# A change to a kernel

A Trainium2 kernel in Tile. Each change is traced through the code before it is run; then its result is given, and at the end why.

## The inputs

From the reference program:

~~~python
D_MODEL = 1024
BATCH = 1
SEQ = 1024
DEPTH = 2
N_EVEN = (DEPTH + 1) // 2
N_ODD = DEPTH // 2
HGRN_DIM = D_MODEL // 2
HGRN_HEAD_DIM = 128
HGRN_HEADS = HGRN_DIM // HGRN_HEAD_DIM
HGRN_CHUNK = 64
S5_DIM = D_MODEL - HGRN_DIM
S5_GROUP = 16
S5_GROUPS = S5_DIM // S5_GROUP
S5_STATE = 64
S5_DT_MIN = 1e-3
S5_DT_MAX = 1e-1
EVEN_IN = 4 * HGRN_DIM + S5_DIM
MLA_HEADS = 8
MLA_Q_RANK = 384
MLA_KV_RANK = 256
MLA_NOPE = 128
MLA_ROPE = 64
MLA_V = 128
MLA_QK = MLA_NOPE + MLA_ROPE
ODD_IN = MLA_Q_RANK + MLA_KV_RANK + MLA_ROPE
ROPE_THETA = 10000.0
Q_BLOCK = 128
D_FF = 2816
CONV_W = 3
EPS = 1e-6
kernel_name = "hybrid_hgrn2_s5_mla_convffn"
~~~

The reference program's inputs, by name, type and shape:

~~~text
x: float32 [1, 1024, 1024]
positions: int32 [1, 1024]
norm_mix_g: float32 [2, 1024]
norm_ffn_g: float32 [2, 1024]
final_norm_g: float32 [1024]
even_w_in: float32 [1, 1024, 2560]
hgrn_lb_logits: float32 [2, 512]
hgrn_norm_g: float32 [1, 512]
s5_a_re: float32 [1, 32, 64]
s5_a_im: float32 [1, 32, 64]
s5_log_dt: float32 [1, 32]
s5_b_re: float32 [1, 32, 64, 16]
s5_b_im: float32 [1, 32, 64, 16]
s5_c_re: float32 [1, 32, 16, 64]
s5_c_im: float32 [1, 32, 16, 64]
s5_d: float32 [1, 512]
s5_w_glu: float32 [1, 512, 512]
s5_b_glu: float32 [1, 512]
even_w_out: float32 [1, 1024, 1024]
odd_w_in: float32 [1, 1024, 704]
mla_q_norm_g: float32 [1, 384]
mla_w_uq: float32 [1, 384, 1536]
mla_kv_norm_g: float32 [1, 256]
mla_w_ukv: float32 [1, 256, 2048]
odd_w_out: float32 [1, 1024, 1024]
ffn_w_in: float32 [2, 1024, 5632]
ffn_conv_w: float32 [2, 3, 2816]
ffn_conv_b: float32 [2, 2816]
ffn_w_out: float32 [2, 2816, 1024]
~~~

## The kernel

This version passes the check below. Parts that the changes do not touch are left out, as marked.

~~~python
import math
from contextlib import ExitStack, contextmanager
import numpy as np
import concourse.bacc as bacc
import concourse.bass as bass
import concourse.tile as tile
from concourse import mybir
from concourse.bass_utils import run_bass_kernel_spmd
from concourse.masks import make_identity
F32 = mybir.dt.float32
F32R = mybir.dt.float32r
BF16 = mybir.dt.bfloat16
I32 = mybir.dt.int32
# ... lines 14 to 16 left out
P = 128
D = 1024
S = 1024
HALF = 512
KD = D // P
TB = HALF // P
FF = 2816
NF = FF // P
EPS = 1e-6
HG = 512
HEADS = 4
S5C = 8
NCH = S // S5C
GROUPS, STATE, GH = 32, 64, 16
GB = 4
QR, KVR, ROPE, NOPE, VD, MH = 384, 256, 64, 128, 128, 8
# ... lines 33 to 40 stand in the diff
TWO_PI_MID = float(np.float32(2 * math.pi - TWO_PI_HI))
TWO_PI_LO = float(np.float32(2 * math.pi - TWO_PI_HI - TWO_PI_MID))
ROUND = 12582912.0
class Trunk:
    def __init__(self, ctx, tc, a, out):
        self.ctx, self.tc, self.nc, self.a, self.out = ctx, tc, tc.nc, a, out
        pool = lambda **k: ctx.enter_context(tc.tile_pool(reuse_waits="tile", **k))
        self.const = pool(name="const", bufs=1)
        self.big = pool(name="big", bufs=7)
        self.small = pool(name="small", bufs=2)
        self.w = pool(name="weights", bufs=1)
        self.ps = pool(name="ps", bufs=1, space=bass.MemoryType.PSUM)
        self.constants()
    @contextmanager
    def weights(self, raw=0, bufs=0, size=1024):
        with self.tc.tile_pool(name="w", bufs=1, reuse_waits="tile") as w:
            base = lambda tag, n: [(self.w, f"{tag}{i}", 1024) for i in range(n)]
# ... lines 58 to 65 stand in the diff
        ring = self.wrings[tag]
        pool, slot, size = ring[0][ring[1] % len(ring[0])]
        ring[1] += 1
        return pool.tile([P, size], dtype, tag=slot, name=tag, bufs=1)
    def psum(self, **banks):
        self.rings, b = {}, 0
        for tag, n in banks.items():
            self.rings[tag] = [list(range(b, b + n)), 0]
            b += n
        assert b <= 8
    def slot(self, tag, shape, dtype=F32, name="slot"):
        bufs = {"h": 2, "hn": 2, "g": 3}[tag]
        return self.big.tile(shape, dtype, tag=tag, name=name, bufs=bufs)
    def bank(self, name="bank", tag="mm"):
        ring = self.rings[tag]
        b = ring[0][ring[1] % len(ring[0])]
        ring[1] += 1
        return self.ps.tile([P, HALF], F32, tag=f"b{b}", name=name, bufs=1)
    def constants(self):
# ... lines 85 to 99 stand in the diff
            nc.scalar.activation(hi, src, AF.Copy)
            nc.vector.tensor_tensor(out=lo, in0=src, in1=hi.bitcast(F32), op=ALU.subtract)
        else:
            if isinstance(scale, float):
                nc.scalar.activation(hi, src, AF.Copy, scale=scale)
            else:
                nc.scalar.activation(hi, src, AF.Identity, scale=scale)
            nc.vector.scalar_tensor_tensor(
                out=lo, in0=src, scalar=scale, in1=hi.bitcast(F32), op0=ALU.mult, op1=ALU.subtract
            )
    def weight(self, src):
        nc = self.nc
        if len(src.shape) == 4:
            _, k, h, c = src.shape
            n = h * c
            view = lambda t: t[:, : k * n].rearrange("p (k h c) -> p k h c", k=k, h=h)
        else:
            _, k, n = src.shape
            view = lambda t: t[:, : k * n].rearrange("p (k n) -> p k n", k=k)
        raw, hi, lo = self.wtile("raw", F32), self.wtile("whi", F32R), self.wtile("wlo", F32R)
        if len(src.shape) == 4:
            for i in range(k):
                nc.sync.dma_start(out=view(raw)[:, i], in_=src[:, i])
        else:
            nc.sync.dma_start(out=view(raw), in_=src)
        self.split(hi[:, : k * n], lo[:, : k * n], raw[:, : k * n])
        v = lambda t: t[:, : k * n].rearrange("p (k n) -> p k n", k=k)
        return v(hi), v(lo)
    def mm3(self, out, l, r, start, stop):
        mm = self.nc.tensor.matmul
        mm(out, l[0], r[0], start=start, stop=False)
        mm(out, l[0], r[1], start=False, stop=False)
# ... lines 132 to 152 stand in the diff
        self.nc.sync.dma_start(out=t, in_=row.to_broadcast([P, D]))
        return t
    def norm_rows(self, h, g, batch=4, tags=("hn", "hn")):
        nc = self.nc
        hi = self.slot(tags[0], [P, KD, HALF], F32R, name="hn_hi")
# ... lines 158 to 170 stand in the diff
                for q in range(2):
                    ps = self.bank(name="tps", tag="t")
                    for k in range(4):
                        nc.tensor.transpose(
                            ps[:, k * P:(k + 1) * P], xn[:, (4 * q + k) * P:(4 * q + k + 1) * P], self.ident
                        )
                    dst = lambda x: x[:, 4 * q:4 * q + 4, t * P:(t + 1) * P]
                    self.split(dst(hi), dst(lo), ps.rearrange("p (k n) -> p k n", k=4))
        return hi, lo
    def exp(self, dst, x, pool, tag):
        V = self.nc.vector
        n = list(x.shape)
# ... lines 183 to 185 left out
        V.tensor_scalar(out=r, in0=x, scalar1=-88.0, scalar2=88.7, op0=ALU.max, op1=ALU.min)
        V.tensor_scalar(out=k, in0=r, scalar1=1.0 / math.log(2.0), scalar2=ROUND, op0=ALU.mult, op1=ALU.add)
        V.tensor_scalar(out=k, in0=k, scalar1=ROUND, scalar2=None, op0=ALU.subtract)
# ... lines 189 to 191 left out
        V.tensor_scalar(out=dst, in0=r, scalar1=1.0 / 5040.0, scalar2=None, op0=ALU.mult)
        for c in (1 / 720.0, 1 / 120.0, 1 / 24.0, 1 / 6.0, 0.5, 1.0):
            V.scalar_tensor_tensor(out=dst, in0=dst, scalar=c, in1=r, op0=ALU.add, op1=ALU.mult)
        V.tensor_scalar(out=k, in0=k, scalar1=127.0, scalar2=8388608.0, op0=ALU.add, op1=ALU.mult)
        V.tensor_copy(i, k)
        V.scalar_tensor_tensor(out=dst, in0=dst, scalar=1.0, in1=i.bitcast(F32), op0=ALU.add, op1=ALU.mult)
    def cmul(self, outr, outi, ar, ai, br, bi, t):
        V = self.nc.vector
        V.tensor_tensor(out=outr, in0=ar, in1=br, op=ALU.mult)
        V.tensor_tensor(out=t, in0=ai, in1=bi, op=ALU.mult)
        V.tensor_tensor(out=outr, in0=outr, in1=t, op=ALU.subtract)
        V.tensor_tensor(out=outi, in0=ar, in1=bi, op=ALU.mult)
        V.tensor_tensor(out=t, in0=ai, in1=br, op=ALU.mult)
        V.tensor_tensor(out=outi, in0=outi, in1=t, op=ALU.add)
    def turn_rows(self, src, rows, cols, name):
        ps = self.bank(name=name, tag="t")
        self.nc.tensor.transpose(ps[:cols, :rows], src, self.ident[:rows, :rows])
        return ps[:cols, :rows]
    def s5_setup(self, sp, setup_pool):
        nc, a = self.nc, self.a
        V = nc.vector
        G, H = GROUPS, GH
# ... lines 214 to 224 left out
        with setup_pool() as tp:
            tmp = lambda shape, name: tp.tile(shape, F32, name=name, bufs=1)
            cols = {}
# ... lines 228 to 320 left out
    def s5_prep(self, sp, st, b, u_dram):
        nc = self.nc
        V, G = nc.vector, nc.gpsimd
        gs = slice(GB * b, GB * (b + 1))
        L = S5C
# ... lines 326 to 328 left out
        m, half = b // 2, b % 2
# ... lines 330 to 355 left out
        ks = sp.tile([GH, GB, P], F32, tag="ks", name="ks", bufs=1)
# ... lines 357 to 369 left out
        ps = self.bank(name="abps", tag="s5p")
# ... lines 371 to 391 left out
        V = nc.vector
        u, ca, tz, abT, cosE, sinE = tables
        L = S5C
# ... lines 395 to 397 left out
        m, half = b // 2, b % 2
        ps = self.bank(name="lsps", tag="s5")
# ... lines 400 to 404 left out
        V.tensor_tensor(out=flat(x), in0=ps, in1=flat(cosE), op=ALU.mult)
        V.tensor_tensor(out=y, in0=y, in1=sinE, op=ALU.mult)
        V.tensor_tensor(out=x, in0=x, in1=y, op=ALU.add)
# ... lines 408 to 414 left out
        V.tensor_tensor(out=y, in0=y, in1=cosE, op=ALU.mult)
        V.tensor_tensor(out=x, in0=x, in1=sinE, op=ALU.mult)
        s = t_("s")
        V.memset(s[:, :, 0], 0.0)
        V.tensor_tensor(out=s[:, :, 1:], in0=y[:, :, :NCH - 1], in1=x[:, :, :NCH - 1], op=ALU.subtract)
        ps = self.bank(name="yps", tag="s5")
# ... lines 421 to 427 left out
        V.tensor_scalar(out=q, in0=q, scalar1=0.044715, scalar2=1.0, op0=ALU.mult, op1=ALU.add)
        V.tensor_tensor(out=q, in0=q, in1=ps, op=ALU.mult)
        nc.scalar.activation(q, q, AF.Tanh, scale=math.sqrt(2 / math.pi))
        V.scalar_tensor_tensor(out=z, in0=q, scalar=1.0, in1=ps, op0=ALU.add, op1=ALU.mult)
# ... lines 432 to 440 left out
        V = nc.vector
# ... lines 442 to 448 left out
        V.tensor_scalar(out=kr, in0=F, scalar1=-1.0, scalar2=1.0, op0=ALU.mult, op1=ALU.add)
        V.tensor_copy(d1[:, ::64], F[:, ::64])
        V.memset(f[:, ::64], 0.0)
        V.tensor_tensor_scan(out=e1, data0=F, data1=d1, initial=0.0, op0=ALU.mult, op1=ALU.add)
# ... lines 453 to 457 left out
        V.tensor_tensor(out=kr, in0=kr, in1=r, op=ALU.mult)
    def hgrn_head(self, hp, hd, kr, qd, el, v, g, ss, state, first):
        nc = self.nc
        V, G = nc.vector, nc.gpsimd
# ... lines 462 to 465 left out
        sm = lambda name: hp.tile([P, 8], F32, tag=name, name=name)
# ... lines 467 to 471 left out
        V.tensor_tensor(out=dec[:, :4], in0=el[:, 0, 0::2], in1=el[:, 0, 1::2], op=ALU.mult)
        qn, qp, k2 = t_("qn"), t_("qp"), t_("k2")
        wide = [P, 8, 64]
        V.tensor_tensor(out=c8(qn), in0=c8(qd), in1=el[:, 1].unsqueeze(2).to_broadcast(wide), op=ALU.mult)
# ... lines 476 to 478 left out
        mm = nc.tensor.matmul
# ... lines 480 to 511 left out
        junk = hp.tile([P, P], F32, tag="hjunk", name="hjunk", bufs=1)
# ... lines 513 to 515 left out
        V.tensor_tensor(out=g[:, :, hs], in0=g[:, :, hs], in1=ops.rearrange("p (n d) -> p n d", n=NP), op=ALU.mult)
# ... lines 517 to 528 left out
    def feature_tiles(self, hn, w, c0, nm, use):
        for m0 in range(0, nm, 2):
            pair = [self.bank(name="ft") for _ in range(2)]
            for kc in range(2):
                col = c0 + m0 * P
                wt = self.weight(w[kc * 512:(kc + 1) * 512, col:col + 2 * P].rearrange("(k p) n -> p k n", p=P))
                for m in range(2):
                    for k in range(4):
                        kk = 4 * kc + k
# ... lines 538 to 543 left out
    def token_tiles(self, hn, w, c0, use):
        acc = [self.bank(name="tt") for _ in range(TB)]
        for k0 in range(0, KD, 2):
            wt = self.weight(w[k0 * P:(k0 + 2) * P, c0:c0 + HALF].rearrange("(k p) n -> p k n", p=P))
            for t in range(TB):
                for k in range(2):
                    kk = k0 + k
                    self.mm3(
                        acc[t], [x[:, kk, t * P:(t + 1) * P] for x in hn], [x[:, k] for x in wt],
                        kk == 0, kk == KD - 1,
                    )
        for t in range(TB):
            use(t, acc[t])
    def even(self, x, g_row, hp, s5_pool, right, y_pool):
        nc, tc, a = self.nc, self.tc, self.a
        V = nc.vector
        w = a["even_w_in"][0]
        vg, kq, ss, el, ya = {}, {}, {}, {}, {}
        def values(half):
            VG = vg[half] = self.slot("g" if half == 0 else "hn", [P, 2, TB, HG], name="vg")
# ... lines 564 to 569 stand in the diff
            values(0)
            if x[1] is None:
                x[1] = self.load_rows(1)
            with tc.high_priority():
                hn.append(self.norm_rows(x[1], g_row, batch=2, tags=("g", "g")))
# ... lines 575 to 577 left out
        uz = self.slot("h", [P, 4, S5C, NCH], F32, name="uz")
# ... lines 579 to 593 left out
        V.tensor_scalar(out=b_glu, in0=b_glu, scalar1=0.5, scalar2=None, op0=ALU.mult)
        one = lambda shape, name: hp.tile(shape, F32, name=name, bufs=1)
        mx, e, lbA, lbB = one([P, 1, HEADS], "lmx"), one([P, 2, HEADS], "le"), one([P, HEADS], "lbA"), one([P, HEADS], "lbB")
        V.tensor_tensor(out=mx[:, 0], in0=lg[:, 0], in1=lg[:, 1], op=ALU.max)
        V.tensor_tensor(out=lg, in0=lg, in1=mx.to_broadcast([P, 2, HEADS]), op=ALU.subtract)
        self.exp(e, lg, hp, "le")
        V.tensor_tensor(out=lbA, in0=e[:, 0], in1=e[:, 1], op=ALU.add)
        V.reciprocal(lbA, lbA)
        V.tensor_tensor(out=lbB, in0=e[:, 0], in1=lbA, op=ALU.mult)
        V.tensor_scalar(out=lbA, in0=lbB, scalar1=-0.5, scalar2=0.5, op0=ALU.mult, op1=ALU.add)
        V.tensor_tensor(out=lbB, in0=lbB, in1=lbA, op=ALU.add)
# ... lines 605 to 614 left out
        def keys(half, h0):
            if h0 == 0:
                kq[half] = self.slot("h" if half == 0 else "hn", [P, 2, HEADS, HALF], name="kq")
                ss[half] = hp.tile([P, TB * HEADS], F32, tag="hss", name="hss")
            KQ = kq[half]
            def gates(m, ps):
# ... lines 621 to 637 left out
        with right("s5_work") as sp:
# ... lines 639 to 653 left out
            for step in SEQ.split():
                kind, at = step[0], [int(c) for c in step[1:]]
                if kind in "kq":
                    features(kind, *at)
                else:
                    {"s": s5_step, "g": gate, "v": values, "o": out, "r": recur}[kind](*at)
        stack.close()
        with y_pool() as yp:
            yb = self.glu(yp, uz, b_glu)
            out(1)
            h = []
            for half in range(2):
# ... lines 666 to 672 stand in the diff
        nc, a = self.nc, self.a
        yb = []
        for half in range(2):
            y = self.slot("g", [P, 2, 4, HALF], F32R, name="yb")
            view = lambda k: zT[:, k, :, half * 64:half * 64 + 64].rearrange("p j c -> p c j")
# ... lines 678 to 680 left out
            for k in range(4):
                self.split(cj(zh[:, k]), cj(zl[:, k]), view(k), scale=0.5)
            for m0 in range(0, 4, 2):
                wt = self.weight(a["s5_w_glu"][0][:, m0 * P:(m0 + 2) * P].rearrange("(k p) n -> p k n", p=P))
                for m in range(2):
                    ps = self.bank(name="glu")
                    for k in range(4):
                        self.mm3(ps, [x[:, k, m * P:(m + 1) * P] for x in wt], [zh[:, k], zl[:, k]], k == 0, k == 3)
                    t = yp.tile([P, HALF], F32, tag="gt", name="gt")
                    nc.scalar.activation(t, ps, AF.Tanh, bias=b[:, 0, m0 + m:m0 + m + 1], scale=0.5)
                    nc.vector.scalar_tensor_tensor(
                        out=cj(t), in0=cj(t), scalar=1.0, in1=view(m0 + m), op0=ALU.add, op1=ALU.mult
                    )
# ... lines 694 to 795 stand in the diff
        assert r <= P
        t = self.small.tile([P, P], F32, tag="rows", name="rows", bufs=1)
        for i, row in enumerate(rows):
            nc.sync.dma_start(out=t[i * n:(i + 1) * n], in_=row.rearrange("(n p) -> n p", p=P))
        ps = self.bank(name="colps", tag="t")
        nc.tensor.transpose(ps[:, :r], t[:r], self.ident[:r, :r])
# ... lines 802 to 821 stand in the diff
        nc.vector.tensor_tensor(
            out=ang, in0=fr.unsqueeze(1).to_broadcast(wide), in1=pos.unsqueeze(2).to_broadcast(wide), op=ALU.mult
        )
        self.reduce(ang, n)
        self.trig(sin, cos, ang, n)
        return cos, sin
    def reduce(self, ang, n):
        V = self.nc.vector
        V.tensor_scalar(out=n, in0=ang, scalar1=1.0 / (2 * math.pi), scalar2=ROUND, op0=ALU.mult, op1=ALU.add)
        V.tensor_scalar(out=n, in0=n, scalar1=ROUND, scalar2=None, op0=ALU.subtract)
# ... lines 832 to 834 left out
        V.tensor_scalar(out=ang, in0=ang, scalar1=lim, scalar2=-lim, op0=ALU.min, op1=ALU.max)
    def trig(self, sin, cos, ang, n):
        nc = self.nc
        V = nc.vector
        nc.scalar.activation(sin, ang, AF.Sin)
        V.scalar_tensor_tensor(out=n, in0=ang, scalar=-1.0, in1=ang, op0=ALU.mult, op1=ALU.max)
        V.tensor_scalar(out=ang, in0=n, scalar1=-1.0, scalar2=math.pi / 2, op0=ALU.mult, op1=ALU.add)
        nc.scalar.activation(cos, ang, AF.Sin)
    def rotate(self, pool, dst, src, cos, sin):
# ... lines 844 to 847 left out
        pc, ps = (pool.tile([P, MH, 2, f], F32, tag="rot" + x, name="rot", bufs=2 if x == "c" else 1)[:, :n] for x in "cs")
        nc.vector.tensor_tensor(out=pc, in0=two(src), in1=cos.unsqueeze(2).to_broadcast(wide), op=ALU.mult)
        nc.vector.tensor_tensor(out=ps, in0=two(src), in1=sin.unsqueeze(2).to_broadcast(wide), op=ALU.mult)
        d = two(dst)
        nc.gpsimd.tensor_tensor(out=d[:, :, 0], in0=pc[:, :, 0], in1=ps[:, :, 1], op=ALU.subtract)
        nc.vector.tensor_tensor(out=d[:, :, 1], in0=pc[:, :, 1], in1=ps[:, :, 0], op=ALU.add)
    def mla(self, h, keep, pool):
        nc, tc, a = self.nc, self.tc, self.a
        NT = S // P
# ... lines 857 to 867 stand in the diff
                gains[name] = tp.tile([P, n], F32, name=name + "_gain", bufs=1)
                nc.sync.dma_start(out=gains[name], in_=a[f"mla_{name}_norm_g"].to_broadcast([P, n]))
            hn = []
# ... lines 871 to 878 stand in the diff
            qr = self.slot("h", [P, NT, MH * ROPE], F32, name="qr")
            parts = (("q", 0, QR, QR, cq), ("kv", QR, KVR + ROPE, KVR, [ck[:, 0], ck[:, 1]]))
            wts = {
                name: [
                    self.weight(w_in[k0 * P:(k0 + 2) * P, c0:c0 + n].rearrange("(k p) n -> p k n", p=P))
                    for k0 in range(0, KD, 2)
                ]
                for name, c0, n, _, _ in parts
            }
            wr = w_uq.rearrange("(k p) (h c) -> p k h c", p=P, c=QK)[:, :, :, NOPE:]
            wide = [P, MH, ROPE // 2]
# ... lines 890 to 903 left out
            for t in range(NT):
                half, tb = t // TB, t % TB
                cols = slice(t * P, (t + 1) * P)
                if tb == 0:
                    kr = tp.tile([P, TB, ROPE], F32, tag="kr", name="kr", bufs=1)
                ss = tp.tile([P, 2], F32, tag="lss", name="lss")
                acc = []
# ... lines 911 to 933 left out
                if tb == TB - 1:
                    span = slice(half * HALF, (half + 1) * HALF)
# ... lines 936 to 951 left out
        with self.weights(), pool("attn") as at:
            self.psum(mm=2, sc=3, o=1, t=2)
            o = [tc.dram_tile([P, MH, HALF], F32, name=f"o_spill{i}") for i in range(2)]
            wkv, heads, vt, scored, last = {}, {}, {}, [], {}
# ... lines 956 to 980 left out
            for hd in range(MH):
                prepare(hd)
                for i in ORDER:
                    scored.append((hd, i, self.scores(at, hd % 2, i, heads[hd], (ka, kb)[hd % 2], (kb, ka)[hd % 2])))
                    if len(scored) > AHEAD:
                        weigh()
                    if hd == MH - 1 and i == ORDER[0]:
                        last[0] = self.gather(o[0], MH - 1)
            while scored:
                weigh()
            h2 = []
            for half in range(2):
                hb = self.slot("h", [P, TB, D], name="h")
                nc.sync.dma_start(out=hb, in_=spill[half])
# ... lines 995 to 1001 stand in the diff
        hi = self.slot("g", [P, MH, HALF], F32R, name="o_hi")
        lo = self.slot("g", [P, MH, HALF], F32R, name="o_lo")
        rows = self.slot("hn", [P, MH, HALF], F32, name="o_rows")
        self.nc.sync.dma_start(out=rows[:, :n], in_=o[:, :n])
        for k in range(n):
            self.split(hi[:, k], lo[:, k], rows[:, k])
        return hi, lo
    def head(self, at, hd, e, wkv, w_uq, cq, ck, qr):
        nc = self.nc
        scale = QK ** -0.5
        wq = self.weight(w_uq[:, hd * QK:hd * QK + NOPE].rearrange("(k p) n -> p k n", p=P))
        qb = self.slot("hn", [P, 3, S], F32R, name="qb")
        kn = []
        pair = slice((hd - e) * ROPE, (hd - e + 2) * ROPE)
        hi, lo = slice(e * ROPE, (e + 1) * ROPE), slice((1 - e) * ROPE, (2 - e) * ROPE)
        for half in range(2):
            span = slice(half * HALF, (half + 1) * HALF)
# ... lines 1019 to 1034 left out
    def scores(self, at, e, i, head, ka, kb):
        nc = self.nc
        sm = self.small
# ... lines 1038 to 1040 left out
        for b in (2 * i, 2 * i + 1):
            rows = slice(b * P, (b + 1) * P)
# ... lines 1043 to 1045 left out
            sc = []
            for c in range(nch):
                n = min(HALF, -(-kmax // 256) * 256 - c * HALF)
                cols = slice(c * HALF, c * HALF + n)
                ps = self.bank(name="score", tag="sc")
                mm = nc.tensor.matmul
# ... lines 1052 to 1083 left out
    def mix(self, at, hd, e, i, pb, vt, o, direct=None):
# ... lines 1085 to 1088 left out
        for j in range(0, len(order), 2):
            ps = self.bank(name="ptps", tag="t")
            hi = at.tile([P, HALF], F32R, tag="pth", name="pth", bufs=3)
            lo = at.tile([P, HALF], F32R, tag="ptl", name="ptl", bufs=3)
# ... lines 1093 to 1103 left out
            for u, (kk, _) in enumerate(order[j:j + 2]):
                self.mm3(
                    ops[:, :256],
                    [vt[:, x, kk, e * VD:(e + 1) * VD] for x in range(2)],
                    [x[:, 256 * u:256 * u + 256] for x in (hi, lo)],
                    j + u == 0, j + u == len(order) - 1,
                )
        c0 = (kA % TB) * P
        if direct is not None:
            self.split(direct[0][:, hd, c0:c0 + 256], direct[1][:, hd, c0:c0 + 256], ops[:, :256])
            return
# ... lines 1115 to 1135 stand in the diff
                    out=o[:, c], in0=h[:, t, c], scalar=r, in1=g_row[:, c], op0=ALU.mult, op1=ALU.mult
                )
                nc.sync.dma_start(out=self.out[t0:t0 + P, c], in_=o[:, c])
        return after
    def load_rows(self, half, then=None):
        h = self.slot("h", [P, TB, D], name="h")
        for t in range(TB):
            if t == 1 and then is not None:
# ... lines 1144 to 1147 left out
def trunk(tc, a, out, parts=("mix0", "ffn0", "mix1", "ffn1")):
    with ExitStack() as ctx:
        T = Trunk(ctx, tc, a, out)
        pool = lambda n, side="left": tc.tile_pool(name=n, bufs=2, reuse_waits="tile", side=side)
        first_g = []
        start = lambda: first_g.append(T.gain(a["norm_mix_g"][0:1])) if parts[0] == "mix0" else None
        h = [T.load_rows(0, start), None if parts[0] == "mix0" else T.load_rows(1)]
        for part in parts:
            if part == "mix0":
                T.psum(mm=4, s5=1, s5p=1, t=2)
                with T.weights(), pool("hgrn") as hp:
                    h = T.even(h, first_g[0], hp, pool, lambda n: pool(n, "right"), lambda: pool("mix_out"))
            elif part == "mix1":
                with pool("mla") as keep:
                    h = T.mla(h, keep, pool)
# ... lines 1163 to 1177 stand in the diff
    "s5_d", "s5_w_glu", "s5_b_glu", "even_w_out", "odd_w_in", "mla_q_norm_g", "mla_w_uq",
    "mla_kv_norm_g", "mla_w_ukv", "odd_w_out", "ffn_w_in", "ffn_conv_w", "ffn_conv_b", "ffn_w_out",
]
def build(shapes, **kw):
    nc = bacc.Bacc("TRN2", target_bir_lowering=False, num_devices=1, dynamic_dma_scratch_size=1024)
    a = {
        n: nc.dram_tensor(f"in_{n}", list(shapes[n]), I32 if n == "positions" else F32, kind="ExternalInput").ap()
        for n in INS
    }
    out = nc.dram_tensor("trunk_out", [S, D], F32, kind="ExternalOutput").ap()
# ... lines 1188 to 1195 left out
~~~

## The check

Each version is built for the chip and then run in the instruction-level simulator with its race detector on. The run must end, and the outputs must be finite and agree with the reference within bounds. A version can fail by a data race, a semaphore race, a deadlock, NaN or inf, wrong values, a read of memory that it has not written, or a refusal by the build. The simulator fills memory that was never written with NaN and refuses most reads of bytes that still belong to an earlier tile. Tile gives a tile its slot at its first write; tiles of one tag take their slots in the order in which the code first writes them, while other ready work may be reordered; a deadlock over slots is found when the kernel is built.

## Change 1, to the kernel above

~~~diff
--- before.py
+++ after.py
@@ -33,8 +33,11 @@
 QK = NOPE + ROPE
 ORDER = (0, 1, 2, 3)
 AHEAD = 2
-ROPE_LAG = 8
+ROPE_LAG = 5
 HM = 5
+FRAW, FW = 0, 1
+EL, OL = (1, 2), (1, 3)
+LASTMAJ, MB, FB = True, (1, 2), (1, 1)
 SEQ = "s g0 s s k00 q00 s r00 k02 r01 q02 s s r02 v1 r03 o0 s g1 s s k10 q10 r10 k12 r11 q12 r12 r13"
 WRAW, WBUFS = 2, 3
 TWO_PI_HI = 6.28125
@@ -58,8 +61,8 @@
             more = lambda tag, n: [(w, f"{tag}{i}", size) for i in range(n)]
             self.wrings = {
                 "raw": [base("raw", WRAW) + more("raw+", raw), 0],
-                "whi": [base("whi", WBUFS) + more("whi+", bufs), 0],
-                "wlo": [base("wlo", WBUFS) + more("wlo+", bufs), 0],
+                "whi": [more("whi+", bufs) + base("whi", WBUFS), 0],
+                "wlo": [more("wlo+", bufs) + base("wlo", WBUFS), 0],
             }
             yield
     def wtile(self, tag, dtype):
@@ -85,15 +88,17 @@
         nc, c = self.nc, self.const
         self.ident = c.tile([P, P], F32, name="ident")
         make_identity(nc, self.ident)
-        self.ident16 = c.tile([P, P], BF16, name="ident16")
-        nc.vector.tensor_copy(self.ident16, self.ident)
+    def causal(self, c):
+        nc = self.nc
+        self.ident16 = c.tile([P, P], BF16, name="ident16", bufs=1)
+        nc.gpsimd.tensor_copy(self.ident16, self.ident)
         mask = self.small.tile([P, P], F32, tag="rows", name="mask", bufs=1)
         nc.gpsimd.memset(mask, 0.0)
         nc.gpsimd.affine_select(
             out=mask, in_=mask, compare_op=ALU.is_ge, fill=-1e30, base=0, pattern=[[-1, P]], channel_multiplier=1
         )
-        self.mask16 = c.tile([P, P], BF16, name="mask16")
-        nc.vector.tensor_copy(self.mask16, mask)
+        self.mask16 = c.tile([P, P], BF16, name="mask16", bufs=1)
+        nc.gpsimd.tensor_copy(self.mask16, mask)
     def split(self, hi, lo, src, scale=None):
         nc = self.nc
         if scale is None:
@@ -132,21 +137,22 @@
         mm(out, l[1], r[0], start=False, stop=stop)
     def rstd(self, ss, n, width):
         nc, sm = self.nc, self.small
-        v = sm.tile([P, width], F32, tag=f"v{width}", name="v", bufs=2)
-        i = sm.tile([P, width], I32, tag=f"vi{width}", name="vi", bufs=2)
-        y = sm.tile([P, width], F32, tag=f"vy{width}", name="vy", bufs=2)
-        t = sm.tile([P, width], F32, tag=f"vt{width}", name="vt", bufs=2)
-        nc.vector.tensor_scalar(out=v, in0=ss, scalar1=1.0 / n, scalar2=EPS, op0=ALU.mult, op1=ALU.add)
-        nc.vector.tensor_scalar(
-            out=i, in0=v.bitcast(I32), scalar1=1, scalar2=None, op0=ALU.logical_shift_right
+        V = nc.vector
+        v, y, t, u = (
+            sm.tile([P, width], F32, tag=f"v{x}{width}", name="v" + x, bufs=2 if width < 16 else 1) for x in " ytu"
         )
-        nc.vector.tensor_scalar(
-            out=y.bitcast(I32), in0=i, scalar1=-1, scalar2=0x5F375A86, op0=ALU.mult, op1=ALU.add
+        V.tensor_scalar(out=v, in0=ss, scalar1=1.0 / n, scalar2=EPS, op0=ALU.mult, op1=ALU.add)
+        V.tensor_scalar(
+            out=y.bitcast(I32), in0=v.bitcast(I32), scalar1=-0.5, scalar2=float(0x5F1FFFF9), op0=ALU.mult, op1=ALU.add
         )
-        for _ in range(3):
-            nc.vector.tensor_tensor(out=t, in0=y, in1=y, op=ALU.mult)
-            nc.vector.scalar_tensor_tensor(out=t, in0=t, scalar=-0.5, in1=v, op0=ALU.mult, op1=ALU.mult)
-            nc.vector.scalar_tensor_tensor(out=y, in0=t, scalar=1.5, in1=y, op0=ALU.add, op1=ALU.mult)
+        V.tensor_tensor(out=t, in0=y, in1=y, op=ALU.mult)
+        V.scalar_tensor_tensor(out=t, in0=t, scalar=-0.703952253, in1=v, op0=ALU.mult, op1=ALU.mult)
+        V.scalar_tensor_tensor(out=y, in0=t, scalar=0.703952253 * 2.38924456, in1=y, op0=ALU.add, op1=ALU.mult)
+        V.tensor_tensor(out=t, in0=y, in1=y, op=ALU.mult)
+        V.tensor_tensor(out=t, in0=t, in1=v, op=ALU.mult)
+        V.tensor_scalar(out=u, in0=t, scalar1=0.375, scalar2=-1.25, op0=ALU.mult, op1=ALU.add)
+        V.tensor_tensor(out=t, in0=t, in1=u, op=ALU.mult)
+        V.scalar_tensor_tensor(out=y, in0=t, scalar=1.875, in1=y, op0=ALU.add, op1=ALU.mult)
         return y
     def gain(self, row):
         t = self.const.tile([P, D], F32, tag="gain", name="gain", bufs=1)
@@ -158,13 +164,12 @@
         lo = self.slot(tags[1], [P, KD, HALF], F32R, name="hn_lo")
         ss = self.small.tile([P, TB], F32, tag="ss", name="ss")
         for b0 in range(0, TB, batch):
-            xs = []
             for t in range(b0, b0 + batch):
-                junk = self.xp.tile([P, D], F32, tag="xn", name="junk", bufs=2)
+                junk = self.xp.tile([P, D], F32, tag=self.xtag, name="junk", bufs=2)
                 nc.scalar.activation(junk, h[:, t], AF.Square, accum_out=ss[:, t:t + 1])
             r = self.rstd(ss[:, b0:b0 + batch], D, batch)
             for t in range(b0, b0 + batch):
-                xn = self.xp.tile([P, D], F32, tag="xn", name="xn", bufs=2)
+                xn = self.xp.tile([P, D], F32, tag=self.xtag, name="xn", bufs=2)
                 nc.vector.scalar_tensor_tensor(
                     out=xn, in0=h[:, t], scalar=r[:, t - b0:t - b0 + 1], in1=g, op0=ALU.mult, op1=ALU.mult
                 )
@@ -564,6 +569,7 @@
             self.token_tiles(
                 hn[half], w, 2 * HG, lambda t, ps: nc.scalar.activation(VG[:, 0, t], ps, AF.Copy)
             )
+        self.xtag = "xn"
         with right("norm") as self.xp:
             with tc.high_priority():
                 hn = [self.norm_rows(x[0], g_row, batch=1)]
@@ -666,7 +672,7 @@
                 hb = self.load_rows(half)
                 tiles = [(y[half][:, 0, k], y[half][:, 1, k]) for y in (yb, ya) for k in range(4)]
                 rows = a["even_w_out"][0]
-                self.project_rows(hb, tiles, [rows[HG:], rows[:HG]])
+                self.project_rows(hb, tiles, [rows[HG:], rows[:HG]], late=EL[half])
                 h.append(hb)
         return h
     def glu(self, yp, zT, b):
@@ -694,102 +700,134 @@
                     self.split(y[:, 0, m0 + m], y[:, 1, m0 + m], t, scale=0.25)
             yb.append(y)
         return yb
-    def ffn(self, L, h, pool, after=None):
+    def ffn(self, L, h, gp, pool, final=None):
         nc, tc = self.nc, self.tc
-        self.xp = pool
+        self.xp, self.xtag = pool, "ct"
         w_in, w_out = self.a["ffn_w_in"][L], self.a["ffn_w_out"][L]
-        taps = self.columns(self.const, [self.a["ffn_conv_w"][L][i] for i in range(3)] + [self.a["ffn_conv_b"][L]], NF, "taps")
+        taps = self.columns(
+            self.const, [self.a["ffn_conv_w"][L][i] for i in range(3)] + [self.a["ffn_conv_b"][L]], NF, "taps"
+        )
         g_row = self.gain(self.a["norm_ffn_g"][L:L + 1])
-        carry = pool.tile([P, NF, 2], F32, name="carry", bufs=1)
-        for half in range(2):
+        hn = []
+        def norm(half):
             with tc.high_priority():
-                hn = self.norm_rows(h[half], g_row)
-            for f0, f1 in ((0, 12), (12, NF)):
-                g = []
-                for f in range(f0, f1, 2):
-                    if (f - f0) % 4 == 0:
-                        gt = self.slot("g", [P, 4, 2, HALF], F32R, name="g")
-                    proj = []
-                    for base in (0, FF):
-                        c0 = base + f * P
-                        pair = [self.bank(name="au") for _ in range(2)]
-                        for kc in range(2):
-                            wt = self.weight(
-                                w_in[kc * 512:(kc + 1) * 512, c0:c0 + 2 * P].rearrange("(k p) n -> p k n", p=P)
+                hn.append(self.norm_rows(h[half], g_row, batch=FB[half], tags=("hn", "hn") if half == 0 else ("g", "g")))
+        norm(0)
+        if L == 0:
+            self.positions()
+        slots = [0]
+        def g_slot():
+            i = slots[0] % 4
+            slots[0] += 1
+            shape = [P, 2, 2, S]
+            return gp.tile(shape, F32R, tag=f"g{i}", name="g", bufs=1) if i < 3 else self.slot("g", shape, F32R, name="g")
+        def up(c0, halves):
+            banks = [{half: self.bank(name="au") for half in halves} for _ in range(2)]
+            for kc in range(2):
+                wt = self.weight(w_in[kc * 512:(kc + 1) * 512, c0:c0 + 2 * P].rearrange("(k p) n -> p k n", p=P))
+                for m in range(2):
+                    for half in halves:
+                        for k in range(4):
+                            kk = 4 * kc + k
+                            self.mm3(
+                                banks[m][half],
+                                [x[:, k, m * P:(m + 1) * P] for x in wt],
+                                [x[:, kk] for x in hn[half]],
+                                kk == 0, kk == KD - 1,
                             )
-                            for m in range(2):
-                                for k in range(4):
-                                    kk = 4 * kc + k
-                                    self.mm3(
-                                        pair[m],
-                                        [x[:, k, m * P:(m + 1) * P] for x in wt],
-                                        [x[:, kk] for x in hn],
-                                        kk == 0, kk == KD - 1,
-                                    )
-                        proj.append(pair)
-                        if base == 0:
-                            gates = [self.conv_gate(pool, pair[m], taps, carry, f + m, half) for m in range(2)]
-                    for m in range(2):
-                        i = (f - f0) % 4 + m
-                        gf = pool.tile([P, HALF], F32, tag="gf", name="gf")
-                        nc.vector.tensor_tensor(out=gf, in0=gates[m], in1=proj[1][m], op=ALU.mult)
-                        self.split(gt[:, i, 0], gt[:, i, 1], gf)
-                        g.append((gt[:, i, 0], gt[:, i, 1]))
-                last = after is not None and f1 == NF
-                self.project_rows(h[half], g, w_out[f0 * P:f1 * P], after=after if last else None, half=half)
-    def conv_gate(self, pool, a, taps, carry, f, half):
-        nc = self.nc
-        ax = pool.tile([P, HALF + 2], F32, tag="ax", name="ax")
-        if half == 0:
-            nc.gpsimd.memset(ax[:, 0:2], 0.0)
+            return banks
+        group = []
+        for f in range(0, NF, 2):
+            gt = g_slot()
+            if f == 0:
+                first = [up(0, (0,)), up(FF, (0,))]
+                norm(1)
+            ax = [pool.tile([P, S + 2], F32, tag="ax", name="ax") for _ in range(2)]
+            ct = [pool.tile([P, S], F32, tag="ct", name="ct") for _ in range(2)]
+            for halves in ((0,), (1,)) if f == 0 else ((0, 1),):
+                span = slice(halves[0] * HALF, (halves[-1] + 1) * HALF)
+                a = first[0] if f == 0 and halves[0] == 0 else up(f * P, halves)
+                for m in range(2):
+                    for half in halves:
+                        nc.scalar.activation(ax[m][:, 2 + half * HALF:2 + (half + 1) * HALF], a[m][half], AF.Copy)
+                    if halves[0] == 0:
+                        nc.gpsimd.memset(ax[m][:, 0:2], 0.0)
+                    self.conv(ct[m], ax[m], taps, f + m, span)
+                u = first[1] if f == 0 and halves[0] == 0 else up(FF + f * P, halves)
+                for m in range(2):
+                    for half in halves:
+                        c = ct[m][:, half * HALF:(half + 1) * HALF]
+                        nc.vector.tensor_tensor(out=c, in0=c, in1=u[m][half], op=ALU.mult)
+                    self.split(gt[:, m, 0, span], gt[:, m, 1, span], ct[m][:, span])
+            group += [(gt[:, m, 0], gt[:, m, 1]) for m in range(2)]
+            done = f == NF - 2
+            if len(group) == 4 or f == 0:
+                f0 = f + 2 - len(group)
+                self.down(h, group, w_out[f0 * P:(f + 2) * P], done, final() if done and final is not None else None)
+                group = []
+    def conv(self, out, ax, taps, f, span):
+        nc = self.nc
+        t = out[:, span]
+        col = lambda i: taps[:, i, f:f + 1]
+        at = lambda s: ax[:, span.start + s:span.stop + s]
+        nc.vector.tensor_scalar(out=t, in0=at(2), scalar1=col(2), scalar2=col(3), op0=ALU.mult, op1=ALU.add)
+        for s in (1, 0):
+            nc.vector.scalar_tensor_tensor(out=t, in0=at(s), scalar=col(s), in1=t, op0=ALU.mult, op1=ALU.add)
+        nc.scalar.activation(t, t, AF.Silu)
+    def down(self, h, x, w, last, final):
+        nc = self.nc
+        nk = len(x)
+        def chunks(col):
+            cols = slice(col * HALF, (col + 1) * HALF)
+            return [
+                self.weight(w[k0 * P:(k0 + 2) * P, cols].rearrange("(k p) n -> p k n", p=P)) for k0 in range(0, nk, 2)
+            ]
+        def block(half, t, col, wts):
+            acc = self.bank(name="row")
+            c0 = half * HALF + t * P
+            for k in range(nk):
+                self.mm3(
+                    acc, [v[:, c0:c0 + P] for v in x[k]], [v[:, k % 2] for v in wts[k // 2]], k == 0, k == nk - 1
+                )
+            part = h[half][:, t, col * HALF:(col + 1) * HALF]
+            nc.vector.tensor_tensor(out=part, in0=part, in1=acc, op=ALU.add)
+            if final is not None:
+                final(h[half], half, t, col)
+        if LASTMAJ and last:
+            both = [chunks(col) for col in range(2)]
+            for half in range(2):
+                for t in range(TB):
+                    for col in range(2):
+                        block(half, t, col, both[col])
         else:
-            nc.gpsimd.tensor_copy(ax[:, 0:2], carry[:, f])
-        nc.scalar.activation(ax[:, 2:], a, AF.Copy)
-        if half == 0:
-            nc.gpsimd.tensor_copy(carry[:, f], ax[:, HALF:])
-        t = pool.tile([P, HALF], F32, tag="ct", name="ct")
-        col = lambda i: taps[:, i, f:f + 1]
-        nc.vector.tensor_scalar(out=t, in0=ax[:, 2:], scalar1=col(2), scalar2=col(3), op0=ALU.mult, op1=ALU.add)
-        for s in (1, 0):
-            nc.vector.scalar_tensor_tensor(
-                out=t, in0=ax[:, s:s + HALF], scalar=col(s), in1=t, op0=ALU.mult, op1=ALU.add
-            )
-        nc.scalar.activation(t, t, AF.Silu)
-        return t
-    def project_rows(self, h, x, w, after=None, half=0, tags=("mm",) * TB):
+            for col in range(2):
+                wts = chunks(col)
+                for half in range(2):
+                    for t in range(TB):
+                        block(half, t, col, wts)
+    def project_rows(self, h, x, w, tags=("mm",) * TB, late=1):
         nc = self.nc
         nk = len(x)
+        def chunk(k0, cols):
+            rows = w if not isinstance(w, list) else w[k0 // 4]
+            r0 = k0 if not isinstance(w, list) else k0 % 4
+            return self.weight(rows[r0 * P:(r0 + 2) * P, cols].rearrange("(k p) n -> p k n", p=P))
         for col in range(2):
             cols = slice(col * HALF, (col + 1) * HALF)
             acc = [self.bank(name="row", tag=tag) for tag in tags]
-            def chunk(k0):
-                n = min(2, nk - k0)
-                rows = w if not isinstance(w, list) else w[k0 // 4]
-                r0 = k0 if not isinstance(w, list) else k0 % 4
-                return self.weight(rows[r0 * P:(r0 + n) * P, cols].rearrange("(k p) n -> p k n", p=P))
-            def block(t, k0, wt):
-                for k in range(min(2, nk - k0)):
-                    kk = k0 + k
-                    self.mm3(
-                        acc[t], [v[:, t * P:(t + 1) * P] for v in x[kk]], [v[:, k] for v in wt], kk == 0, kk == nk - 1
-                    )
-            def add(t):
-                nc.vector.tensor_tensor(out=h[:, t, cols], in0=h[:, t, cols], in1=acc[t], op=ALU.add)
-                if after is not None:
-                    after(h, half, t, col)
-            if after is not None and col == 1:
-                wts = [chunk(k0) for k0 in range(0, nk, 2)]
+            done = nk - 2 * (late if col else 1)
+            for ks in [(k0,) for k0 in range(0, done, 2)] + [tuple(range(done, nk, 2))]:
+                wts = [chunk(k0, cols) for k0 in ks]
                 for t in range(TB):
-                    for k0 in range(0, nk, 2):
-                        block(t, k0, wts[k0 // 2])
-                    add(t)
-            else:
-                for k0 in range(0, nk, 2):
-                    wt = chunk(k0)
-                    for t in range(TB):
-                        block(t, k0, wt)
-                for t in range(TB):
-                    add(t)
+                    for k0, wt in zip(ks, wts):
+                        for k in range(2):
+                            kk = k0 + k
+                            self.mm3(
+                                acc[t], [v[:, t * P:(t + 1) * P] for v in x[kk]], [v[:, k] for v in wt],
+                                kk == 0, kk == nk - 1,
+                            )
+                    if ks[-1] == nk - 2:
+                        nc.vector.tensor_tensor(out=h[:, t, cols], in0=h[:, t, cols], in1=acc[t], op=ALU.add)
     def columns(self, pool, rows, n, name="cols"):
         nc = self.nc
         r = len(rows) * n
@@ -802,20 +840,22 @@
         c = pool.tile([P, len(rows), n], F32, tag=name, name=name, bufs=1)
         nc.vector.tensor_copy(c, ps[:, :r].rearrange("p (i n) -> p i n", n=n))
         return c
+    def positions(self):
+        nc, nb = self.nc, S // P
+        t = self.small.tile([P, P], F32, tag="rows", name="rows", bufs=1)[:nb]
+        nc.sync.dma_start(out=t.bitcast(I32), in_=self.a["positions"].rearrange("o (t p) -> (o t) p", p=P))
+        nc.vector.tensor_copy(t, t.bitcast(I32))
+        ps = self.bank(name="posps", tag="t")
+        nc.tensor.transpose(ps[:, :nb], t, self.ident[:nb, :nb])
+        self.pos = self.const.tile([P, nb], F32, name="pos", bufs=1)
+        nc.vector.tensor_copy(self.pos, ps[:, :nb])
     def rope_tables(self, pool):
         nc = self.nc
         nb, nf = S // P, ROPE // 2
         freq = (np.float32(10000.0) ** (-np.arange(0, ROPE, 2, dtype=np.float32) / np.float32(ROPE))).astype(np.float32)
         fr = pool.tile([P, nf], F32, name="freq", bufs=1)
         nc.sync.dma_start(out=fr, in_=nc.inline_tensor(freq.reshape(1, nf), name="rope_freq").ap().to_broadcast([P, nf]))
-        pi = pool.tile([nb, P], I32, name="pos_i", bufs=1)
-        nc.sync.dma_start(out=pi, in_=self.a["positions"].rearrange("o (t p) -> (o t) p", p=P))
-        pf = pool.tile([nb, P], F32, name="pos_f", bufs=1)
-        nc.vector.tensor_copy(pf, pi)
-        ps = self.bank(name="posps")
-        nc.tensor.transpose(ps[:, :nb], pf, self.ident[:nb, :nb])
-        pos = pool.tile([P, nb], F32, name="pos", bufs=1)
-        nc.vector.tensor_copy(pos, ps[:, :nb])
+        pos = self.pos
         wide = [P, nb, nf]
         ang, n = (pool.tile([P, MH, 2, nf], F32, tag="rot" + x, name="ang", bufs=2 if x == "c" else 1)[:, :, 0] for x in "cs")
         sin, cos = (pool.tile(wide, F32, name=x, bufs=1) for x in ("sin", "cos"))
@@ -857,11 +897,12 @@
         w_in = a["odd_w_in"][0]
         w_uq, w_ukv = a["mla_w_uq"][0], a["mla_w_ukv"][0]
         spill = [tc.dram_tile([P, TB, D], F32, name=f"h_spill{i}") for i in range(2)]
+        self.causal(keep)
         ka = keep.tile([P, S], F32R, name="ka", bufs=1)
         kb = keep.tile([P, S], F32R, name="kb", bufs=1)
-        with self.weights(0, 5, 768), pool("mla_in") as tp:
+        with pool("mla_in") as tp, self.weights(0, 5, 768), pool("norm", "right") as self.xp:
             self.psum(mm=6, t=2)
-            self.xp = tp
+            self.xtag = "xn"
             g_row = self.gain(a["norm_mix_g"][1:2])
             gains = {}
             for name, n in (("q", QR), ("kv", KVR)):
@@ -871,8 +912,9 @@
             for half in range(2):
                 with tc.high_priority():
                     tags = ("hn", "hn") if half == 0 else ("h", "g")
-                    hn.append(self.norm_rows(h[half], g_row, tags=tags))
-                    nc.sync.dma_start(out=spill[half], in_=h[half])
+                    hn.append(self.norm_rows(h[half], g_row, batch=MB[half], tags=tags))
+                    for t in range(TB):
+                        nc.sync.dma_start(out=spill[half][:, t], in_=h[half][:, t])
             cos, sin = self.rope_tables(tp)
             cq = [self.slot("g", [P, QR // P, S], F32R, name=n) for n in ("cq_hi", "cq_lo")]
             ck = self.slot("h", [P, 2, KVR // P, S], F32R, name="ckv")
@@ -995,7 +1037,7 @@
                 h2.append(hb)
                 hi, lo = last[0] if half == 0 else self.gather(o[1], MH)
                 self.project_rows(
-                    hb, [(hi[:, k], lo[:, k]) for k in range(MH)], a["odd_w_out"][0], tags=("mm", "mm", "sc", "sc")
+                    hb, [(hi[:, k], lo[:, k]) for k in range(MH)], a["odd_w_out"][0], tags=("mm", "mm", "sc", "sc"), late=OL[half]
                 )
         return h2
     def gather(self, o, n):
@@ -1115,21 +1157,22 @@
         ot = at.tile([P, 256], F32, tag="ot", name="ot")
         nc.scalar.activation(ot, ops[:, :256], AF.Copy)
         nc.sync.dma_start(out=o[:, hd, c0:c0 + 256], in_=ot)
-    def final(self, g_row, pool):
-        nc = self.nc
+    def final(self, pool):
+        nc = self.nc
+        g_row = self.gain(self.a["final_norm_g"].rearrange("(o d) -> o d", o=1))
         ss = {}
         def after(h, half, t, col):
             cols = slice(col * HALF, (col + 1) * HALF)
             if col == 0:
                 ss[t] = pool.tile([P, 2], F32, tag="fss", name="fss", bufs=4)
-            junk = pool.tile([P, HALF], F32, tag="fj", name="fj")
+            junk = pool.tile([P, S + 2], F32, tag="ax", name="fj")[:, :HALF]
             nc.scalar.activation(junk, h[:, t, cols], AF.Square, accum_out=ss[t][:, col:col + 1])
             if col == 0:
                 return
             s = ss[t]
             nc.vector.tensor_tensor(out=s[:, 0:1], in0=s[:, 0:1], in1=s[:, 1:2], op=ALU.add)
             r = self.rstd(s[:, 0:1], D, 1)
-            o = pool.tile([P, D], F32, tag="fo", name="o")
+            o = pool.tile([P, D], F32, tag="ct", name="o")
             t0 = half * HALF + t * P
             for c in (slice(0, HALF), slice(HALF, D)):
                 nc.vector.scalar_tensor_tensor(
@@ -1163,15 +1206,8 @@
             else:
                 L = int(part[3])
                 T.psum(mm=6, t=2)
-                with T.weights(1, 2), pool(part) as fp:
-                    last = None
-                    if part == parts[-1]:
-                        fin = fp.tile([P, D], F32, name="final_g", bufs=1)
-                        tc.nc.sync.dma_start(
-                            out=fin, in_=a["final_norm_g"].rearrange("(o d) -> o d", o=1).to_broadcast([P, D])
-                        )
-                        last = T.final(fin, fp)
-                    T.ffn(L, h, fp, after=last)
+                with T.weights(FRAW, FW), pool("g") as gp, pool(part, "right") as fp:
+                    T.ffn(L, h, gp, fp, final=(lambda: T.final(fp)) if part == parts[-1] else None)
 INS = [
     "x", "positions", "norm_mix_g", "norm_ffn_g", "final_norm_g", "even_w_in", "hgrn_lb_logits",
     "hgrn_norm_g", "s5_a_re", "s5_a_im", "s5_log_dt", "s5_b_re", "s5_b_im", "s5_c_re", "s5_c_im",
~~~

### Trace

1. Hunks, in the diff's order:
 - Constants: `ROPE_LAG` 8 to 5; new `FRAW, FW`, `EL, OL`, `LASTMAJ, MB, FB`.
 - `weights`: in the whi and wlo rings the extra slots now precede the base slots.
 - `causal`: ident16 and mask16 move from const to `keep`, cast on GpSimd.
 - `rstd`: new seed and two refinement steps; tags `v `, `vy`, `vt`, `vu`.
 - `norm_rows`: tag from `self.xtag`.
 - `even`: `xtag` and `late=EL[half]`.
 - `ffn`: both halves per weight, gp tags g0..g2, big tag g, tags ax and ct, new `conv` and `down`.
 - `project_rows`: `late` chunks.
 - `positions` during ffn0, kept in const `pos`.
 - `mla`: pools reordered, norm pool on the right, spill per row tile.
 - `final`: shares gain, ax and ct.
 - `trunk`: new ffn pools.

2. `rstd`. The seed is `-0.5 * int(v) + 0x5F1FFFF9`. The Trainium skill (VectorE) says integer operands are converted and exact only below 2^24, so the seed loses low bits, about 64 units out of a 2^23 mantissa. Does that spoil the result? First step: t = -0.70395·v·y², then (t + 1.68191)·y, which is 0.70395·y·(2.38924 − v·y²), the tuned Newton form, with error below about 1e-3. Second: t = v·y², u = 0.375t − 1.25, y·(1.875 + t·u). At t = 1 this is 1.875 − 0.875 = 1. It is the cubic step, giving rounding-level error. The shift is gone, so no bit operation is mixed with arithmetic. All four tiles are written before being read.

3. `causal`. `nc.gpsimd.tensor_copy(self.ident16, self.ident)` reads and writes SBUF, legal for GpSimd. mask16 reads `mask` after memset and affine_select, three GpSimd instructions in a row that Tile orders. `self.causal(keep)` precedes the attention that uses both, and `keep` stays open throughout mla.

4. `positions`. The int DMA fills `t.bitcast(I32)` of [8,128]; the copy converts in place at equal addresses and element size. The transpose reads t[:8], writes 8 columns of a t-ring bank, and `self.pos` is copied out. ffn0 runs before mix1, so `pos = self.pos` in `rope_tables` has its writer. The tag rows, bufs=1, was used by `columns`, whose tile is dead by then.

5. ffn slots of big. hn0 takes both hn slots; `norm(1)` takes two g slots; one g slot remains. `g_slot` gives f=0,2,4 to g0,g1,g2 and f=6 to big g; f=8,10,12 return to gp; f=14 needs big g again. Could f=14 wait for hn1, which is read until f=20? Slots come from a free pool; f=6's tile is released once `down` of the group (6,8) ends, before f=14. No cycle. The gp tags repeat similarly: g0 at f=0 is consumed by the immediate down, g1 of f=2 by the down after f=4, before f=10.

6. Groups. f=0 alone (nk 2), then (2,4), (6,8), (10,12), (14,16), (18,20). The last has f=20 = NF−2, `done` true, length 4, rows 18·128 to 22·128 = 2816. Every group is used.

7. ffn banks, mm=6. f=0: two ups of 2 banks take b0..b3; norm(1) uses only t banks; up(0,(1,)) takes b4,b5; up(FF,(1,)) takes b0,b1, freed by the ACT copies of half 0. At f=2, up takes 4 and the second up 4 more: two of them reuse banks of the first up, freed by ACT copies that depend on the first up and on free `ax` slots, not on the second up. Closed.

8. ax and ct. norm(1)'s junk and xn use tag ct, written before the conv's two ct tiles in code order, and depend on no conv. Conv half 0 reads ax columns 0..513: 0..1 from memset, 2..513 from the copy. Half 1 reads 512..1025, where 514..1025 are new and 512,513 come from half 0. For f≥2 span is 0..1024 with all 1026 columns written. No unwritten read, and the old carry is not needed.

9. Weight slots. ffn has 3+1 = 4 whi and 4 wlo. Last down: `both` holds 2 columns × 2 chunks = 4. Exactly fits. Ordinary down holds 2. `project_rows` in mla with `late=3` holds chunks k0=2,4,6, i.e. 3, and `self.weights()` has 3. even's `late` is at most 2. In `project_rows` done for late=3 is 2, ks = (0,), (2,4,6), so start at kk 0 and stop at kk 7 each happen once per accumulator.

10. `final`. It is called after all norms, so the single gain slot has no remaining reader of the ffn gain. Order half, t, col gives `ss[t]` at col 0 before col 1. fj is an ax tile cut to 512, o a ct tile of 1024; both convolutions are finished earlier in code order.

11. Space in ffn, bytes: big 7·16384 = 114688; gp 49152; ax 2·4128 (padded) = 8256; ct 8192; fss 128; base weights 32768; extra 8192; const 512+4096+352+32 = 4992. Sum 226368. small: rows 512, ss 64, rstd widths 1 and 2 512, width 16 256: 1344, giving 227712. The active size is 229376, less the 1024 scratch named in `build`: 228352. At most 640 bytes remain for the small tiles in left-out lines of `scores`, which cannot be counted. Tight, yet not shown over; moving ident16, mask16 and narrowing rstd freed bytes.

12. mla. Eight chunks of `wts` (sizes 768 and 640) fill the 5+3 slots; all fit in 768. The ninth chunk now lands in a 768 slot; a 4-head piece of `wr` is 3·4·64 = 768, fitting if so cut. `ROPE_LAG = 5` might bring rope weights forward while `wts` is still read at t=6,7, which would press on those 8 slots; the lines that decide this are left out, so it remains open.

13. Spill: four row DMAs write `spill[half][:, t]`, and the later full load reads all four rows, ordered by tracked dependencies.

14. Forecast. No printed line gives a fault. The riskiest new access is the second use of big g at f=14, closed by the down of group (6,8) releasing f=6's tile. Residual risk is the thin margin of step 11 and the unseen use of `ROPE_LAG`, either of which would stop the build.

Verdict before the run: it passes the check (chance of passing: 71 in 100).

### Result

The version passed the check.

## Why change 1 passed

A near version deadlocked:

~~~text
DeadlockException: Deadlock detected!
Tile gain_8602 (needed by I-8603, InstDMACopy from kernel.py::146) is waiting for a slot of tag 'gain' (without tag= or offset=, a tile's tag is its name) of pool 'const' (bufs=1); all of that tag's slots are held by gain_4117.
Tile ax_4825 (needed by I-4943, InstMemset from kernel.py::739) is waiting for a slot of tag 'ax' (without tag= or offset=, a tile's tag is its name) of pool 'ffn0' (bufs=2); all of that tag's slots are held by ax_4259, ax_4260.
Tile junk_4408 (needed by I-4409, InstActivation from kernel.py::157) is waiting for a slot of tag 'ct' of pool 'ffn0' (bufs=2); all of that tag's slots are held by ct_4261, ct_4262.
[cut]
~~~

From that version to this one (the hunks that bear on the fault; 12 others are left out):

~~~diff
--- before.py
+++ after.py
@@ -726,11 +740,12 @@
         for f in range(0, NF, 2):
             gt = g_slot()
+            if f == 0:
+                first = [up(0, (0,)), up(FF, (0,))]
+                norm(1)
             ax = [pool.tile([P, S + 2], F32, tag="ax", name="ax") for _ in range(2)]
             ct = [pool.tile([P, S], F32, tag="ct", name="ct") for _ in range(2)]
             for halves in ((0,), (1,)) if f == 0 else ((0, 1),):
-                if halves == (1,):
-                    norm(1)
                 span = slice(halves[0] * HALF, (halves[-1] + 1) * HALF)
-                a = up(f * P, halves)
+                a = first[0] if f == 0 and halves[0] == 0 else up(f * P, halves)
                 for m in range(2):
                     for half in halves:
@@ -739,5 +754,5 @@
                         nc.gpsimd.memset(ax[m][:, 0:2], 0.0)
                     self.conv(ct[m], ax[m], taps, f + m, span)
-                u = up(FF + f * P, halves)
+                u = first[1] if f == 0 and halves[0] == 0 else up(FF + f * P, halves)
                 for m in range(2):
                     for half in halves:
~~~

The risky place is tag `ct`, bufs=2, shared by the norm's `junk` and `xn` (through `self.xtag`) and by the two conv tiles. At f=0 each `ct[m]` spans both halves: conv of half 0 writes columns 0 to 511, conv of half 1 writes 512 to 1023. So neither is released before half 1 is done, and half 1 multiplies by `hn[1]`.

The near version called `norm(1)` in the halves loop, under `if halves == (1,)`, after half 0 had written both tiles. The message shows it: `junk_4408` waits for a `ct` slot while `ct_4261` and `ct_4262` hold both. Those wait for half 1, which waits for `norm(1)`: a cycle. `ax_4825` waiting on `ax_4259` and `ax_4260`, likely the next trip's tile, and `gain_8602` waiting on `gain_4117`, likely the next norm's gain, look like work queued behind it.

This version runs `first = [up(0, (0,)), up(FF, (0,))]` and then `norm(1)` before any `ax` tile or any of the conv's `ct` tiles is written. Half 0's projections need `hn[0]`, weight slots and PSUM banks, but no `ax` or `ct` tile: four of the six banks are held, and the transposes use the separate `t` ring. The norm's `ct` tiles come and go first. The deciding rule, slot at first write and in code order within a tag, is the check's; the code supplies the cycle.

The trace in hindsight. The forecast was right. Step 8 decided it: "written before the conv's two ct tiles in code order, and depend on no conv". Step 7 supports it by placing the four early banks in a ring of six, with half 1 reusing b0 and b1 after the ACT copies.

Step 14 calls the second use of big g the riskiest; its closure holds, but the near version broke at `ct`, which step 8 had already closed.

The pass settles for the build the thin margin of step 11 and the `ROPE_LAG` doubt of step 12. Both rested on left-out lines, and the chip was not run.

To carry over. When a helper borrows a tag that a loop's long-lived tiles also use, check that it is called before those tiles are first written, that their release does not need the helper's result, or that the tag has slots enough for the helper's tiles beside them.
